# A change to a kernel

A Trainium2 kernel in Tile. Each change is traced through the code before it is run; then its result is given, and at the end why.

## The inputs

From the reference program:

~~~python
D_MODEL = 1024
BATCH = 1
SEQ = 1024
DEPTH = 2
CTX_LEN = 256
GRID_W = 64
CHUNK = 64
EPS = 1e-6
MLSTM_HEAD_DIM = 128
MLSTM_WIDTH = D_MODEL // 2
MLSTM_HEADS = MLSTM_WIDTH // MLSTM_HEAD_DIM
S5_WIDTH = D_MODEL - MLSTM_WIDTH
S5_GROUP = 16
S5_GROUPS = S5_WIDTH // S5_GROUP
S5_STATE = 64
GDN_HEAD_DIM = 128
GDN_WIDTH = D_MODEL
GDN_HEADS = GDN_WIDTH // GDN_HEAD_DIM
FFN_HIDDEN = ((8 * D_MODEL + 3 * 256 - 1) // (3 * 256)) * 256
EVEN_IN = 4 * MLSTM_WIDTH + 4 * MLSTM_HEADS + S5_WIDTH
ODD_IN = 4 * GDN_WIDTH + 4 * GDN_HEADS
kernel_name = "hybrid_mlstm_s5_gdn_prefix_dit"
~~~

The reference program's inputs, by name, type and shape:

~~~text
x: float32 [1, 1024, 1024]
c: float32 [1, 1024]
ctx: float32 [1, 256, 1024]
c_ctx: float32 [1024]
ada_w: float32 [2, 1024, 6144]
ada_b: float32 [2, 6144]
norm1_w: float32 [2, 1024]
norm2_w: float32 [2, 1024]
ffn_w1: float32 [2, 1024, 2816]
ffn_w3: float32 [2, 1024, 2816]
ffn_w2: float32 [2, 2816, 1024]
final_norm_w: float32 [1024]
ev_w_in: float32 [1, 1024, 2576]
ev_i_bias: float32 [1, 2, 4]
ev_f_bias: float32 [1, 2, 4]
ev_head_norm_w: float32 [1, 512]
ev_lam_re: float32 [1, 2, 32, 64]
ev_lam_im: float32 [1, 2, 32, 64]
ev_log_dt: float32 [1, 2, 32]
ev_b_re: float32 [1, 2, 32, 64, 16]
ev_b_im: float32 [1, 2, 32, 64, 16]
ev_c_re: float32 [1, 2, 32, 16, 64]
ev_c_im: float32 [1, 2, 32, 16, 64]
ev_d: float32 [1, 512]
ev_w_glu: float32 [1, 512, 1024]
ev_w_out: float32 [1, 1024, 1024]
od_w_in: float32 [1, 1024, 4128]
od_conv_w: float32 [1, 3, 3, 1, 3072]
od_a_log: float32 [1, 2, 8]
od_dt_bias: float32 [1, 2, 8]
od_head_norm_w: float32 [1, 1024]
od_w_out: float32 [1, 1024, 1024]
~~~

## The kernel

This version passes the check below. Parts that the changes do not touch are left out, as marked.

~~~python
from contextlib import ExitStack
import concourse.bass as bass
import concourse.tile as tile
from concourse import mybir
F32 = mybir.dt.float32
F32R = mybir.dt.float32r
BF16 = mybir.dt.bfloat16
I32 = mybir.dt.int32
AF = mybir.ActivationFunctionType
ALU = mybir.AluOpType
AX = mybir.AxisListType
PSUM = bass.MemoryType.PSUM
DRAM = bass.MemoryType.DRAM
P = 128
D = 1024
KB = D // P
NCTX = 256
NLAT = 1024
T = NCTX + NLAT
NCH = T // P
CHUNKS = [(0, 256), (256, 512), (768, 512)]
EPS = 1e-6
BIG = -1.0e30
# ... lines 24 to 29 stand in the diff
        self.tc = tc
        self.nc = tc.nc
        self.ins = ins
        self.out = out
        self.dumps = dumps or {}
        self.stop = stop
# ... lines 36 to 38 left out
    def pool(self, name, bufs=1, space=None, st=None, other=False):
        if other:
            self.tc.swap_default_side()
            try:
                return self.pool(name, bufs, space, st)
            finally:
                self.tc.swap_default_side()
        kw = {} if space is None else {"space": space}
        if space is not DRAM:
            kw["reuse_waits"] = "tile"
        return (st or self.ctx).enter_context(self.tc.tile_pool(name=name, bufs=bufs, **kw))
    def tri(self, out, fill_keep, fill_else, base, chan, step, op):
        nc = self.nc
        nc.gpsimd.memset(out, fill_keep)
        nc.gpsimd.affine_select(out=out, in_=out, pattern=[[step, out.shape[-1]]], compare_op=op,
                                fill=fill_else, base=base, channel_multiplier=chan)
    def constants(self):
        nc, c = self.nc, self.const
        self.ident = c.tile([P, P], F32, name="ident")
# ... lines 58 to 68 left out
        for _ in range(iters):
# ... lines 70 to 72 left out
    def load_w(self, w, r0, kb, c0, n=P, scale=None, pool=None):
        nc = self.nc
        raw = self.wraw.tile([P, KB * P], F32, name="w_raw")[:, :kb * n].rearrange("p (k n) -> p k n", n=n)
# ... lines 76 to 86 left out
    def mm3(self, ps, lhs, rhs, first, last):
        (lh, ll), (rh, rl) = lhs, rhs
        mm = self.nc.tensor.matmul
        mm(ps, lh, rh, start=first, stop=False)
        mm(ps, lh, rl, start=False, stop=False)
        mm(ps, ll, rh, start=False, stop=last)
    def dense(self, w, rhs, kb, n, c0=0, order=None, mid=0):
# ... lines 94 to 99 left out
    def cond_prepare(self):
        nc, ins = self.nc, self.ins
        with self.tc.tile_pool(name="cp", bufs=1) as cp:
# ... lines 103 to 121 left out
            nr = cp.tile([64, P], F32, name="n_rows")
# ... lines 123 to 136 left out
        for _ in self.cond_steps(i, m):
# ... lines 138 to 152 left out
        pt = self.psm.tile([P, 512], F32, name="a_pt", tag="pm")
# ... lines 154 to 157 left out
        bias = self.adab[:, i, m * 8:(m + 1) * 8].rearrange("p (j h) -> p j h", h=2).unsqueeze(3)
# ... lines 159 to 168 left out
    def norm_rstd(self, ssum_cols, n, scale=1.0 / D):
        nc = self.nc
        v = self.small.tile([P, 16], F32, name="nv")
        nc.vector.tensor_scalar(out=v[:, :n], in0=ssum_cols, scalar1=scale, scalar2=EPS, op0=ALU.mult, op1=ALU.add)
        y = self.small.tile([P, 16], F32, name="ny")
        self.rsqrt(y[:, :n], v[:, :n], self.small, [P, n])
        return y[:, :n]
# ... lines 176 to 189 left out
        sq = self.ntmp.tile([P, 512], F32, name="ntmp")[:, :n]
# ... lines 191 to 204 left out
    def norm_part(self, i, s, ci, o, n, hs, rstd=None):
# ... lines 206 to 231 left out
        for _ in range(n):
# ... lines 233 to 235 left out
        for _ in self.side:
# ... lines 237 to 240 left out
        return self.tc.manual_schedule(engines={e.PE, e.Activation, e.DVE, e.Pool})
# ... lines 242 to 258 left out
        for ci, (t0, n) in enumerate(CHUNKS):
# ... lines 260 to 276 left out
    FWD = list(range(NCH))
    BWD = [1, 0] + list(range(NCH - 1, 1, -1))
    def even_consts(self):
# ... lines 280 to 287 left out
        self.identb = c.tile([P, P], BF16, name="identb")
        nc.vector.tensor_copy(self.identb, self.ident)
        self.maskb = []
        for r in range(2):
            f = self.small.tile([P, P], F32, name="mk_f")
            nc.gpsimd.memset(f, 0.0)
            nc.gpsimd.affine_select(out=f, in_=f, pattern=[[1 - 2 * r, P]], compare_op=ALU.is_ge,
                                    fill=BIG, base=0, channel_multiplier=2 * r - 1)
# ... lines 296 to 298 left out
    def onehot(self, out, row):
        nc = self.nc
        nc.gpsimd.memset(out, 0.0)
        nc.gpsimd.affine_select(out=out, in_=out, pattern=[[0, out.shape[-1]]], compare_op=ALU.not_equal,
                                fill=1.0, base=-row, channel_multiplier=1)
# ... lines 304 to 313 left out
    def mlstm_gates(self, hs, gk):
        nc, ins = self.nc, self.ins
        tmp = ExitStack()
        gp = self.pool("mgt", 1, st=tmp)
        w_in = ins["ev_w_in"][0]
        raw = gp.tile([P, KB, 16], F32, name="wg_raw")
# ... lines 320 to 329 left out
        bias = gp.tile([P, 1], F32, name="g_bias")
# ... lines 331 to 335 left out
        for ci, (t0, n) in enumerate(CHUNKS):
# ... lines 337 to 339 left out
        for c0 in range(0, NCH, 4):
# ... lines 341 to 362 left out
        bcol = gk.tile(S, F32, name="g_b")
# ... lines 364 to 378 left out
        for c0 in range(0, NCH, 4):
            k = min(4, NCH - c0)
            pt = self.psm.tile([P, 512], F32, name="g_pt", tag="pm")
            for c in range(k):
                nc.tensor.transpose(pt[:64, c * P:(c + 1) * P], bp[:, c0 + c].rearrange("p r x -> p (r x)"), self.ident)
            nc.scalar.copy(out=brow[:, c0 * P:(c0 + k) * P], in_=pt[:64, :k * P])
        d0 = gp.tile([64, NCH, P], F32, name="g_d0")
# ... lines 386 to 389 left out
        nc.vector.tensor_copy(d0[32:64, 2:9, P - 1], ftr[32:64, 3:10])
        d0f = d0.rearrange("p c t -> p (c t)")
        mrow = gp.tile([64, T], F32, name="g_mrow")
        sc = nc.vector.tensor_tensor_scan
        sc(out=mrow[0:32], data0=d0f[0:32], data1=brow[0:32], initial=0.0, op0=ALU.add, op1=ALU.max)
        cr = slice(NCTX - 1, None, -1)
# ... lines 396 to 405 stand in the diff
            pt = self.psm.tile([P, 512], F32, name="g_pt", tag="pm")
            for c in range(k):
                nc.tensor.transpose(pt[:, c * 64:(c + 1) * 64], mrow[:, (c0 + c) * P:(c0 + c + 1) * P], self.ident[:64, :64])
            for r in range(2):
                nc.vector.tensor_copy(mt[:, r, c0:c0 + k], pt[:, :k * 64].rearrange("p (c r x) -> p c r x", r=2, x=32)[:, :, r, 0:4])
        psm = self.psm.tile([P, 512], F32, name="g_psm", tag="pm")
        eh = gp.tile([P, 2, P], F32, name="g_eh")
        self.onehot(eh[:, 0], P - 1)
        self.onehot(eh[:, 1], 0)
        for r in range(2):
            nc.tensor.matmul(psm[:, 40 * r:40 * r + 40], eh[:, r], mt[:, r].rearrange("p c h -> p (c h)"), start=True, stop=True)
        ml = gp.tile(S, F32, name="g_ml")
        nc.vector.tensor_copy(ml.rearrange("p r c h -> p (r c h)"), psm[:, :80])
        mo = gp.tile(S, F32, name="g_mo")
        nc.vector.tensor_tensor(out=mo, in0=ml, in1=Ft, op=ALU.add)
        mi = gp.tile(S, F32, name="g_mi")
        for r in range(2):
            self.shift_chunks(mi[:, r], mo[:, r], r)
        ex = gk.tile([P, 4, 2, NCH, 4], F32, name="g_ex")
        nc.vector.tensor_tensor(out=ex[:, 0], in0=mi, in1=mt, op=ALU.subtract)
        nc.vector.scalar_tensor_tensor(out=ex[:, 1].rearrange("p r c h -> p (r c h)"), in0=F.rearrange("p r c h -> p (r c h)"),
                                       scalar=-1.0, in1=mt.rearrange("p r c h -> p (r c h)"), op0=ALU.mult, op1=ALU.subtract)
        nc.vector.tensor_tensor(out=ex[:, 2], in0=bcol, in1=ml, op=ALU.subtract)
        nc.vector.tensor_tensor(out=ex[:, 3], in0=mi, in1=ml, op=ALU.subtract)
# ... lines 430 to 448 stand in the diff
        for c0, k in ((0, 4), (6, 4), (4, 2)):
            pt = self.psd.tile([P, 512], F32, name="k_pt", tag="pd")
            for c in range(k):
                nc.tensor.transpose(pt[:, c * P:(c + 1) * P], kT[:, (c0 + c) * P:(c0 + c + 1) * P], self.ident)
            for r in range(2):
                nc.vector.tensor_tensor(out=kd[r][:, c0:c0 + k], in0=pt[:, :k * P].rearrange("p (c d) -> p c d", d=P),
                                        in1=self.g_kw[:, r, c0:c0 + k, h:h + 1].to_broadcast([P, k, P]), op=ALU.mult)
            pv = self.psd.tile([P, 512], F32, name="v_pt", tag="pd")
            for c in range(k):
                nc.tensor.transpose(pv[:, c * P:(c + 1) * P], vT[:, (c0 + c) * P:(c0 + c + 1) * P], self.ident)
            nc.scalar.copy(out=vx[:, c0:c0 + k, 0:P], in_=pv[:, :k * P].rearrange("p (c d) -> p c d", d=P))
            yield
        cs = t["cs"] = [dp.tile([P, NCH, 130], F32, name=f"cs{r}") for r in range(2)]
        for i in range(NCH - 1):
            for r, order in enumerate((self.FWD, self.BWD)):
                c, nx = order[i], order[i + 1]
                pc = self.psd.tile([P, 512], F32, name="c_ps", tag="pd")
                nc.tensor.matmul(pc[:, :129], kd[r][:, c], vx[:, c, 0:129], start=True, stop=True)
                if i == 0:
                    nc.vector.tensor_copy(cs[r][:, nx, 0:129], pc[:, :129])
                else:
                    nc.vector.scalar_tensor_tensor(out=cs[r][:, nx, 0:129], in0=cs[r][:, c, 0:129],
# ... lines 471 to 563 stand in the diff
        self.s5k = k = self.pool("s5q", 1, st=st, other=True)
        with ExitStack() as s1:
            p = self.pool("s5p", 1, st=s1, other=True)
            rows = p.tile([96, P], F32, name="s5_rows")
            ld = p.tile([32, 2], F32, name="s5_ld")
# ... lines 569 to 571 left out
            nc.vector.tensor_copy(rows[64:96].rearrange("p (j n) -> p j n", j=2), ld.unsqueeze(2).to_broadcast([32, 2, 64]))
            pt = self.psm.tile([P, 512], F32, name="s5_pt", tag="pm")
            nc.tensor.transpose(pt[:, :96], rows, self.ident[:96, :96])
# ... lines 575 to 586 left out
            def ts(o, a_, s1_, s2_, o0, o1):
# ... lines 588 to 612 left out
            cs, sn, cq, sq = new("cos"), new("sin"), new("cq"), new("sq")
# ... lines 614 to 655 left out
            den, nr, cr, cim, t1 = new("den"), new("nr"), new("cr"), new("ci"), new("t1")
# ... lines 657 to 695 left out
    def s5_in_matrices(self, st):
# ... lines 697 to 699 left out
        for r in range(2):
            for a0 in range(0, 16, 4):
# ... lines 702 to 704 left out
                ts = slice(0, 8) if r == 0 else slice(7, None, -1)
# ... lines 706 to 721 left out
    def s5_out_matrices(self):
# ... lines 723 to 725 left out
        with ExitStack() as s1:
# ... lines 727 to 735 left out
            for q in range(4):
                for r in range(2):
                    ett = lambda o, a, b, op: nc.vector.tensor_tensor(out=o, in0=a, in1=b, op=op)
                    aa = slice(r * 16 + q * 4, r * 16 + q * 4 + 4)
                    sh = [P, 4, 9, 16]
                    tc_ = slice(0, 9) if r == 0 else slice(8, None, -1)
                    pc_ = lambda t: t[:, tc_, aa].rearrange("p t a -> p a t").unsqueeze(3).to_broadcast(sh)
                    cv = lambda ri: ct[:, ri, r, q * 4:q * 4 + 4].unsqueeze(2).to_broadcast(sh)
                    wc = p.tile([P, 4, 2, 144], F32, name="s5_wc", bufs=2)
                    x1 = p.tile(sh, F32, name="s5_xc", bufs=2)
                    for ri, (b0, b1) in enumerate(((pr, npi), (npi, pr))):
                        o = wc[:, :, ri].rearrange("p a (t q) -> p a t q", q=16)
                        ett(x1, pc_(b0), cv(0), ALU.mult)
# ... lines 749 to 759 stand in the diff
                        for ri in range(2):
                            nc.tensor.matmul(pk[32 * a4:32 * a4 + 32, :P], bz[:, ri, r * 16 + q * 4 + a4].rearrange("p j q -> p (j q)"),
                                             wc[:, a4, ri, k0:k0 + P], start=(ri == 0), stop=(ri == 1), tile_position=(0, 32 * a4))
                    if r == 0:
                        V.tensor_copy(kt[:, q, 112:240], pk[:, :P])
# ... lines 765 to 769 left out
            tv = self.tt_dr.rearrange("(b g) p s x -> (g p) b s x", b=4)
            for i in range(8):
                nc.sync.dma_start(out=tv[:, :, i], in_=kt[:, :, 16 * i:16 * i + P])
    def s5_inputs(self, hs, mp):
        nc = self.nc
        w_in = self.ins["ev_w_in"][0]
        self.u_dr = self.dr.tile([512, 8, self.C5], F32, name="u_dr")
        for ub in range(4):
            w = self.load_w(w_in, 0, KB, 2064 + ub * P)
            for ci, (t0, n) in enumerate(CHUNKS):
                ps = self.dense(w, lambda k: (hs[ci][0][:, k], hs[ci][1][:, k]), KB, n)
                ut = mp.tile([P, 512], F32, name="mp_t")[:, :n].rearrange("p (s c) -> p s c", s=8)
                nc.scalar.copy(out=ut[:, ::-1], in_=ps.rearrange("p (c s) -> p s c", s=8))
                nc.sync.dma_start(out=self.u_dr[ub * P:(ub + 1) * P, :, t0 // 8:(t0 + n) // 8], in_=ut)
    def s5_u(self, pool, a0, n):
        u = pool.tile([P, n, self.C5], F32, name="s5_uu")
        self.nc.sync.dma_start(out=u, in_=self.u_dr[32 * a0:32 * a0 + 16 * n].rearrange("(g p) s c -> (p s) g c", p=16))
        return u
    def s5_states(self, st):
# ... lines 789 to 795 stand in the diff
        for a in range(16):
            if a % 4 == 0:
                u4 = self.s5_u(ld, a, 8)
            u = u4[:, 2 * (a % 4):2 * (a % 4) + 2]
            wb = ld.tile([P, 2, 2, P], F32, name="s5_wb")
            nc.sync.dma_start(out=wb, in_=self.wb_dr[a])
            for r in range(2):
                ps = self.psm.tile([P, 512], F32, name="s5_ps", tag="pm")
                for ri in range(2):
                    for j in range(2):
                        nc.tensor.matmul(ps[64 * j:64 * j + 64, ri * C:(ri + 1) * C], wb[:, r, ri, 64 * j:64 * j + 64], u[:, j],
                                         start=True, stop=True)
                src = ps[:, :2 * C].rearrange("p (i c) -> p i c", i=2)
                if r == 0:
                    nc.scalar.copy(out=bst[:, :, a, 0, 1:1 + C], in_=src)
                else:
                    nc.scalar.copy(out=bst[:, :, a, 1, 0:32], in_=src[:, :, 0:32])
                    nc.scalar.copy(out=bst[:, :, a, 1, 33:33 + C - 32], in_=src[:, :, 32:C])
        s5l.close()
        sl = lambda f, b, rev=False: bass.AP(bst.tensor, bst.offset + f + (16 * 2 * 162 if rev else 0),
                                             [bst.ap[0], [-16 * 2 * 162 if rev else 16 * 2 * 162, 2], [324, 16], [162 + b - f, 2]])
        fslot = lambda i: i + 1
        bslot = lambda i: 31 - i if i < 32 else 160 - (i - 32)
        tp = self.pool("s5t", 2, st=st, other=True)
        for i in range(1, C):
            f0, b0, f1, b1 = fslot(i - 1), bslot(i - 1), fslot(i), bslot(i)
            t1 = tp.tile([P, 2, 16, 2], F32, name="s5_t1")
            t2 = tp.tile([P, 2, 16, 2], F32, name="s5_t2")
            nc.vector.tensor_tensor(out=t1, in0=self.a_re, in1=sl(f0, b0), op=ALU.mult)
            nc.vector.tensor_tensor(out=t2, in0=self.a_im, in1=sl(f0, b0, True), op=ALU.mult)
# ... lines 826 to 869 stand in the diff
        self.cond_unit(0, 0)
        self.cond_unit(0, 1)
        hs = []
        nc = self.nc
        for ci, (t0, n) in enumerate(CHUNKS):
            rstd = self.norm_rstd(self.ssq[:, t0 // P:(t0 + n) // P], n // P)
            hs.append(self.acts(ci))
            for _ in self.norm_part(0, 0, ci, 0, n, hs[ci], rstd):
                pass
            nc.sync.dma_start(out=self.x_dr[:, :, t0:t0 + n].rearrange("k p t -> p k t"), in_=self.x[ci])
        return hs
    def mlstm_project(self, hs, mp, cond):
        nc = self.nc
        w_in = self.ins["ev_w_in"][0]
        self.p_dr = self.dr.tile([16, P, T], F32, name="p_dr")
        for h in range(4):
            for i, (f, sc) in ((1, (AF.Copy, 128.0 ** -0.5)), (2, (AF.Copy, 1.0)), (0, (AF.Copy, 1.0)), (3, (AF.Tanh, 0.5))):
                w = self.load_w(w_in, 0, KB, i * 512 + h * P)
                for ci, (t0, n) in enumerate(CHUNKS):
                    ps = self.dense(w, lambda k: (hs[ci][0][:, k], hs[ci][1][:, k]), KB, n)
                    t = mp.tile([P, 512], F32, name="mp_t")[:, :n]
                    nc.scalar.activation(out=t, in_=ps, func=f, scale=sc)
                    nc.sync.dma_start(out=self.p_dr[4 * h + i, :, t0:t0 + n], in_=t)
                for _ in range(2):
                    next(cond, None)
    def s5_glu(self, st):
        nc, C = self.nc, self.C5
        wg = self.ins["ev_w_glu"][0]
        gp = self.pool("glu", 1, st=st)
# ... lines 899 to 910 stand in the diff
            wb = self.load_w(wg, 0, 4, 512 + m * P)
            bo = gq.tile([P, C, 8], F32, name="glu_o")
            for s0, ns in ((0, 3), (3, 3), (6, 2)):
                sl = slice(s0 * C, (s0 + ns) * C)
                rhs = lambda k: (yh[:, k, sl], yl[:, k, sl])
                pg = self.dense(wb, rhs, 4, ns * C)
                th = gq.tile([P, 3 * C], F32, name="glu_t")
                nc.scalar.activation(out=th[:, :ns * C], in_=pg, func=AF.Tanh, scale=0.5)
                pa = self.dense(wa, rhs, 4, ns * C)
                nc.vector.scalar_tensor_tensor(out=bo[:, :, s0:s0 + ns].rearrange("p c s -> p s c"), in0=th[:, :ns * C].rearrange("p (s c) -> p s c", c=C),
                                               scalar=1.0, in1=pa.rearrange("p (s c) -> p s c", c=C), op0=ALU.add, op1=ALU.mult)
                yield
            nc.sync.dma_start(out=self.ydr[4 + m], in_=bo.rearrange("p c s -> p (c s)"))
    def out_proj(self, i, w_out, chunks, st, scale, first, after):
# ... lines 925 to 928 left out
        for ci in chunks:
            t0, n = CHUNKS[ci]
            yh, yl = ys[ci] = self.acts(ci)
            for k in self.late:
                raw = oq.tile([P, 512], F32, name="y_raw")
# ... lines 934 to 941 left out
        for ci in chunks:
            t0, n = CHUNKS[ci]
# ... lines 944 to 967 left out
    def ffn(self, i, chunks, hs, w0, st, cond, unit, after):
        nc, ins = self.nc, self.ins
        w2 = ins["ffn_w2"][i]
        G = 2 if i == 0 else 3
        nt = sum(CHUNKS[ci][1] for ci in chunks)
        gp = self.pool("fg", G + 1, st=st)
        nb = FFN // P
        nw = 8 // G
        wp = self.pool("fw", KB // nw - 2, st=st) if G > 2 else None
        gates = {}
        def up(m, w, mid=0):
            gh = gp.tile([P, nt], F32R, name="g_hi")
            gl = gp.tile([P, nt], F32R, name="g_lo")
            for ci in chunks:
                t0, n = CHUNKS[ci][0] - T + nt, CHUNKS[ci][1]
# ... lines 983 to 995 left out
        def down_block(ms, w, d, c0, ci, o, n):
            t0 = CHUNKS[ci][0] - T + nt + o
# ... lines 998 to 1035 left out
    def layer0(self):
        self.x_dr = self.dr.tile([KB, P, T], F32, name="x_dr")
        self.ydr = self.dr.tile([KB, P, T], F32, name="ydr")
        so = ExitStack()
# ... lines 1040 to 1042 left out
        with ExitStack() as s0:
# ... lines 1044 to 1052 left out
            mp = self.pool("mp", 3, st=s0)
            with ExitStack() as s1:
# ... lines 1055 to 1057 left out
            self.s5_out_matrices()
            sk.close()
            self.s5_states(s5)
            self.araw = self.pool("araw", 2, st=s0)
            self.mlstm_project(hs, mp, self.cond_many([(0, m) for m in range(2, 6)]))
        with ExitStack() as s0:
# ... lines 1064 to 1084 stand in the diff
        self.xp = self.pool("xp", 1, st=xst, other=True)
        self.nacc = self.pool("nacc", 3, st=xst, other=True)
        self.ntmp = self.pool("ntmp", 4, st=xst, other=True)
        self.sums = {}
        self.late = late
        hs, hn = {}, {}
# ... lines 1091 to 1094 left out
        self.order = ExitStack()
        with ExitStack() as s0:
# ... lines 1097 to 1102 left out
    def layer1_norm(self, ci, o, n, hs):
# ... lines 1104 to 1106 left out
        if ci > 0:
            t0 = CHUNKS[ci][0] + o
            self.nc.sync.dma_start(out=self.x_dr[:, :, t0:t0 + n].rearrange("k p t -> p k t"), in_=self.x[ci][:, :, o:o + n])
    LCH = 8
    def odd_consts(self, c):
# ... lines 1112 to 1115 left out
        with ExitStack() as s1:
# ... lines 1117 to 1119 left out
            for b in range(3):
                nc.gpsimd.affine_select(out=f, in_=f, pattern=[[-1, 20], [0, P]], compare_op=ALU.not_equal,
                                        fill=1.0, base=-32 * b, channel_multiplier=1)
            nc.vector.tensor_copy(self.sel3, f)
        m = {}
        def tri(name, parts):
            f = c.tile([P, P], F32, name="m_f", bufs=2)
            nc.gpsimd.memset(f, 1.0)
            for p0, p1, up in parts:
                s = 1 if up else -1
                nc.gpsimd.affine_select(out=f[p0:p1], in_=f[p0:p1], pattern=[[s, P]], compare_op=ALU.is_ge,
                                        fill=0.0, base=-s * p0, channel_multiplier=-s)
# ... lines 1132 to 1136 left out
        parts = [(0, 64, True), (64, P, False)]
# ... lines 1138 to 1153 left out
        V.reciprocal(out=a, in_=a)
# ... lines 1155 to 1164 left out
    def gdn_gates(self, hs, gk):
        nc, ins = self.nc, self.ins
        tmp = ExitStack()
        gp = self.pool("dgt", 1, st=tmp, other=True)
        w_in = ins["od_w_in"][0]
        raw = gp.tile([P, KB, 32], F32, name="dg_raw")
# ... lines 1171 to 1180 left out
        bias = gp.tile([P, 1], F32, name="dg_bias")
# ... lines 1182 to 1185 left out
        for ci, (t0, n) in enumerate(CHUNKS):
# ... lines 1187 to 1190 left out
        for c0 in range(0, NCH, 4):
# ... lines 1192 to 1266 left out
        wc = lambda i: self.wcv[:, blk, i:i + 1]
# ... lines 1268 to 1280 left out
        for t0 in range(0, off + NLAT, 512):
# ... lines 1282 to 1288 left out
        for c0 in range(0, nch, 4):
# ... lines 1290 to 1313 left out
        kT = tp.tile([P, T], F32, name="d_fT", bufs=3)
        self.conv_block(hs, D + h * P, 8 + h, kT, True, qp)
        self.nc.sync.dma_start(out=self.k_dr[h], in_=kT)
        qT = tp.tile([P, NLAT], F32, name="d_qT", bufs=2)
        self.conv_block(hs, h * P, h, qT, False, qp)
        self.gdn_gate(hs, h, qp)
        vT = tp.tile([P, T], F32, name="d_fT", bufs=3)
# ... lines 1321 to 1325 left out
        kT, qT, vT = kqv
# ... lines 1327 to 1330 left out
        for _ in range(Y1):
# ... lines 1332 to 1352 left out
        for _ in range(Y2):
# ... lines 1354 to 1366 left out
        for _ in range(Y3):
            yield
        for c0 in (2, 6):
# ... lines 1370 to 1378 left out
        for _ in range(Y4):
            yield
        for c0, k in ((0, 2), (2, 4), (6, 4)):
# ... lines 1382 to 1465 left out
        for nm, n, src in (("kT", T, self.k_dr[h]), ("vt", T, self.v_dr[h].rearrange("p c d -> p (c d)")), ("kt", T, self.kt_dr[h].rearrange("p c d -> p (c d)")),
                           ("q0", NLAT, self.q_dr[h, 0]), ("q1", NLAT, self.q_dr[h, 1]), ("at0", NLAT, self.at_dr[h, 0].rearrange("p c t -> p (c t)")),
                           ("at1", NLAT, self.at_dr[h, 1].rearrange("p c t -> p (c t)"))):
# ... lines 1469 to 1471 left out
    def gdn_inverse(self, h, t, dp, sp):
        nc = self.nc
        Y = t["Y"] = [dp.tile([P, NCH, P], F32, name=f"e_Y{r}") for r in range(2)]
        flat = lambda a: a.rearrange("p c t -> p (c t)")
        new = lambda nm, k: sp.tile([P, 4, P], F32, name=nm)[:, :k]
        for c0, k in ((0, 2), (6, 4), (2, 4)):
# ... lines 1478 to 1508 left out
        kT, Y = t["kT"], t["Y"]
# ... lines 1510 to 1518 left out
        banks = lambda nm: [self.psm.tile([P, 512], F32, name=nm, tag="pm")[:, :P] for r in range(2)]
# ... lines 1520 to 1541 left out
                ps, Sn = banks("e_ps"), tiles("e_S")
# ... lines 1543 to 1567 left out
        for c0 in (4, 0):
# ... lines 1569 to 1586 left out
        def drive(main, fill):
            while True:
                with self.tc.high_priority(offset=600):
                    if next(main, self_end) is self_end:
                        break
                for f in fill:
                    next(f, None)
            for f in fill:
                for _ in f:
                    pass
# ... lines 1597 to 1599 left out
        for _ in self.gdn_inverse(0, t, dp, sp):
# ... lines 1601 to 1610 left out
        for _ in last[0]:
            pass
    def layer1(self):
        nc, dr = self.nc, self.dr
# ... lines 1615 to 1683 left out
        rstd = self.norm_rstd(self.norm_sums((ci, o), n), n // P)
# ... lines 1685 to 1718 left out
~~~

## The check

Each version is built for the chip and then run in the instruction-level simulator with its race detector on. The run must end, and the outputs must be finite and agree with the reference within bounds. A version can fail by a data race, a semaphore race, a deadlock, NaN or inf, wrong values, a read of memory that it has not written, or a refusal by the build. The simulator fills memory that was never written with NaN and refuses most reads of bytes that still belong to an earlier tile. Tile gives a tile its slot at its first write; tiles of one tag take their slots in the order in which the code first writes them, while other ready work may be reordered; a deadlock over slots is found when the kernel is built. The race detector takes semaphore waits and drains, with what follows from them, as order. Queue order serves between TensorE's matmuls and transposes, except in the row-tile case below; on another engine it does not order a compute instruction's write after an earlier compute instruction's read, whatever the distance. It also counts as data races, when nothing orders them, two engines on one PSUM bank and 32-partition quadrant, reads included; two matmuls from different row tiles of one tiling mode into one bank and quadrant; and two Pool instructions in which different Q7 cores both read or both write the same 16 partitions, the cores being counted from each operand's start partition. A wait on an engine's compute instruction covers its earlier compute instructions. Most reads of SBUF or PSUM bytes last written under another tensor's name are refused, padding included.

## Change 1, to the kernel above

~~~diff
--- before.py
+++ after.py
@@ -24,6 +24,7 @@
 FFN = 2816
 HP = 400
 Y1, Y2, Y3, Y4, Y5 = 3, 4, 3, 1, 2
+N1, N2, N3 = 85, 30, 60
 self_end = object()
 class Kernel:
     def __init__(self, tc, ins, out, dumps=None, stop=None):
@@ -396,10 +397,16 @@
         sc(out=mrow[32:64, cr], data0=d0f[32:64, cr], data1=brow[32:64, cr], initial=0.0, op0=ALU.add, op1=ALU.max)
         lr = slice(T - 1, NCTX - 1, -1)
         sc(out=mrow[32:64, lr], data0=d0f[32:64, lr], data1=brow[32:64, lr], initial=mrow[32:64, 0:1], op0=ALU.add, op1=ALU.max)
-        nm = gk.tile([P, T], F32, name="g_nm")
-        nc.vector.memset(nm[64:128], 0.0)
-        nc.vector.tensor_scalar(out=nm[0:64], in0=mrow, scalar1=-1.0, scalar2=None, op0=ALU.mult)
-        self.negm = nm
+        n1 = gk.tile([P, T], BF16, name="g_n1")
+        n2 = gk.tile([64, T], BF16, name="g_n2")
+        nr = gp.tile([64, T], F32, name="g_nr")
+        nd = gp.tile([64, T], BF16, name="g_nd")
+        nc.vector.tensor_scalar(out=n1[0:64], in0=mrow, scalar1=-1.0, scalar2=None, op0=ALU.mult)
+        nc.vector.scalar_tensor_tensor(out=nr, in0=mrow, scalar=-1.0, in1=n1[0:64], op0=ALU.mult, op1=ALU.subtract)
+        nc.vector.tensor_copy(nd, nr)
+        nc.vector.tensor_tensor(out=n2, in0=nr, in1=nd, op=ALU.subtract)
+        nc.sync.dma_start(out=n1[64:128], in_=nd)
+        self.negm = n1, n2
         mt = gp.tile(S, F32, name="g_mt")
         for c0 in range(0, NCH, 8):
             k = min(8, NCH - c0)
@@ -430,19 +437,27 @@
         nc.scalar.activation(out=ex, in_=ex, func=AF.Exp)
         self.g_b = bcol
         self.g_ainter, self.g_em, self.g_kw, self.g_alpha = (ex[:, i] for i in range(4))
-        self.sel = gk.tile([P, 8, P], F32, name="g_sel")
+        self.sel = gk.tile([P, 8, P], BF16, name="g_sel")
         for r in range(2):
             for h in range(4):
-                self.onehot(self.sel[:, r * 4 + h], 32 * r + h)
+                f = gp.tile([P, P], F32, name="g_self", bufs=2)
+                nc.gpsimd.memset(f, 0.0)
+                for b in range(2):
+                    nc.gpsimd.affine_select(out=f, in_=f, pattern=[[0, P]], compare_op=ALU.not_equal, fill=1.0,
+                                            base=-(64 * b + 32 * r + h), channel_multiplier=1)
+                nc.gpsimd.tensor_copy(self.sel[:, r * 4 + h], f)
         tmp.close()
+    GROUPS = [(h, c0, k) for h in range(4) for c0, k in ((4, 4), (0, 4), (8, 2))]
+    def mlstm_load(self, h, t, dp, wp):
+        nc = self.nc
+        for nm, i, p in (("vT", 2, wp), ("kT", 1, dp), ("qT", 0, dp)):
+            t[nm] = p.tile([P, T], F32, name=nm)
+            nc.sync.dma_start(out=t[nm], in_=self.p_dr[4 * h + i])
+        t["so"] = dp.tile([P, T], F32, name="so")
+        nc.sync.dma_start(out=t["so"], in_=self.p_dr[4 * h + 3])
     def mlstm_states(self, h, t, dp, wp):
         nc = self.nc
-        for nm, i in (("kT", 1), ("qT", 0)):
-            t[nm] = dp.tile([P, T], F32, name=nm)
-            nc.sync.dma_start(out=t[nm], in_=self.p_dr[4 * h + i])
-        vT = wp.tile([P, T], F32, name="vT")
-        nc.sync.dma_start(out=vT, in_=self.p_dr[4 * h + 2])
-        kT = t["kT"]
+        kT, vT = t["kT"], t["vT"]
         vx = t["vx"] = dp.tile([P, NCH, 130], F32, name="vx")
         nc.gpsimd.memset(vx[:, :, 128:130], 1.0)
         kd = [wp.tile([P, NCH, P], F32, name=f"kd{r}") for r in range(2)]
@@ -471,93 +486,126 @@
                                                    scalar=self.g_alpha[:, r, c, h:h + 1], in1=pc[:, :129],
                                                    op0=ALU.mult, op1=ALU.add)
             yield
-    def mlstm_outputs(self, h, t, wp, sp):
-        nc = self.nc
-        kT, qT, vx, cs = t["kT"], t["qT"], t["vx"], t["cs"]
-        so = wp.tile([P, T], F32, name="so")
-        nc.sync.dma_start(out=so, in_=self.p_dr[4 * h + 3])
-        for c0, k in ((4, 4), (8, 2), (0, 4)):
-            pst = self.psm.tile([P, 512], F32, name="s_ps", tag="pm")
+    def mlstm_weights(self, g, t, u, sp):
+        nc = self.nc
+        h, c0, k = g
+        pst = self.psm.tile([P, 512], F32, name="s_ps", tag="pm")
+        for c in range(k):
+            sl = slice((c0 + c) * P, (c0 + c + 1) * P)
+            nc.tensor.matmul(pst[:, c * P:(c + 1) * P], t["kT"][:, sl], t["qT"][:, sl], start=True, stop=True)
+        sst = sp.tile([P, 512], F32, name="sst")
+        nc.scalar.copy(out=sst[:, :k * P], in_=pst[:, :k * P])
+        yield
+        u["e"] = []
+        sl = slice(c0 * P, (c0 + k) * P)
+        for r in range(2):
+            pe = self.psm.tile([P, 512], F32, name="e_ps", tag="pm")
+            sel = self.sel[:, r * 4 + h]
+            nc.tensor.matmul(pe[:, :k * P], sel, self.negm[0][:, sl], start=True, stop=False)
+            nc.tensor.matmul(pe[:, :k * P], sel[0:64], self.negm[1][:, sl], start=False, stop=False)
+            nc.tensor.matmul(pe[:, :k * P], self.identb, self.maskb[r][:, :k].rearrange("p c t -> p (c t)"), start=False, stop=True)
+            e = sp.tile([P, 512], F32, name=f"e_sb{r}")
             for c in range(k):
-                sl = slice((c0 + c) * P, (c0 + c + 1) * P)
-                nc.tensor.matmul(pst[:, c * P:(c + 1) * P], kT[:, sl], qT[:, sl], start=True, stop=True)
-            sst = sp.tile([P, 512], F32, name="sst")
-            nc.scalar.copy(out=sst[:, :k * P], in_=pst[:, :k * P])
-            hsum = sp.tile([P, 4, P], F32, name="hsum")[:, :k]
-            es = []
-            for r in range(2):
-                pe = self.psm.tile([P, 512], F32, name="e_ps", tag="pm")
-                nc.tensor.matmul(pe[:, :k * P], self.sel[:, r * 4 + h], self.negm[:, c0 * P:(c0 + k) * P], start=True, stop=False)
-                nc.tensor.matmul(pe[:, :k * P], self.identb, self.maskb[r][:, :k].rearrange("p c t -> p (c t)"), start=False, stop=True)
-                e = sp.tile([P, 512], F32, name=f"e_sb{r}")
-                for c in range(k):
-                    nc.scalar.activation(out=e[:, c * P:(c + 1) * P], in_=pe[:, c * P:(c + 1) * P], func=AF.Exp,
-                                         bias=self.g_b[:, r, c0 + c, h:h + 1])
-                nc.gpsimd.tensor_tensor(out=e[:, :k * P], in0=e[:, :k * P], in1=sst[:, :k * P], op=ALU.mult)
-                es.append(e)
+                nc.scalar.activation(out=e[:, c * P:(c + 1) * P], in_=pe[:, c * P:(c + 1) * P], func=AF.Exp,
+                                     bias=self.g_b[:, r, c0 + c, h:h + 1])
+            nc.gpsimd.tensor_tensor(out=e[:, :k * P], in0=e[:, :k * P], in1=sst[:, :k * P], op=ALU.mult)
+            u["e"].append(e)
+            yield
+    def mlstm_heads(self, g, t, u, sp):
+        nc = self.nc
+        h, c0, k = g
+        qT, vx, cs = t["qT"], t["vx"], t["cs"]
+        hsum = u["h"] = sp.tile([P, 4, P], F32, name="hsum")[:, :k]
+        zs = [sp.tile([P, 4, 130], F32, name=f"z{r}") for r in range(2)]
+        for r in range(2):
+            z = zs[r]
+            for c in range(k):
+                cc = c0 + c
+                pz = self.psm.tile([P, 512], F32, name="z_ps", tag="pm")
+                inter = cc != (0, 1)[r]
+                if inter:
+                    nc.tensor.matmul(pz[:, 256:385], qT[:, cc * P:(cc + 1) * P], cs[r][:, cc, 0:129], start=True, stop=True)
+                nc.tensor.matmul(pz[:, :129], u["e"][r][:, c * P:(c + 1) * P], vx[:, cc, 0:129], start=True, stop=True)
+                nc.scalar.copy(out=z[:, c, 0:129], in_=pz[:, :129])
+                if inter:
+                    nc.vector.scalar_tensor_tensor(out=z[:, c, 0:129], in0=pz[:, 256:385],
+                                                   scalar=self.g_ainter[:, r, cc, h:h + 1], in1=z[:, c, 0:129],
+                                                   op0=ALU.mult, op1=ALU.add)
+                if c % 2 == 1:
+                    yield
+            den = sp.tile([P, 4], F32, name="den")[:, :k]
+            dz = z[:, :k, 128]
+            nc.vector.scalar_tensor_tensor(out=den, in0=dz, scalar=-1.0, in1=dz, op0=ALU.mult, op1=ALU.max)
+            nc.vector.tensor_tensor(out=den, in0=den, in1=self.g_em[:, r, c0:c0 + k, h], op=ALU.max)
+            nc.vector.reciprocal(out=den, in_=den)
+            zz = z[:, :k, 0:P]
+            nc.gpsimd.tensor_tensor(out=hsum if r == 0 else zz, in0=zz, in1=den.unsqueeze(2).to_broadcast([P, k, P]), op=ALU.mult)
+            if r == 1:
+                nc.gpsimd.tensor_tensor(out=hsum, in0=hsum, in1=zz, op=ALU.add)
+        ss = sp.tile([P, 4], F32, name="hss")[:, :k]
+        sq = sp.tile([P, P], F32, name="hsq")
+        for c in range(k):
+            nc.scalar.activation(out=sq, in_=hsum[:, c], func=AF.Square, accum_out=ss[:, c:c + 1])
+        rstd = self.norm_rstd(ss, k, 1.0 / P)
+        nc.vector.tensor_tensor(out=hsum, in0=hsum, in1=rstd.unsqueeze(2).to_broadcast([P, k, P]), op=ALU.mult)
+        yield
+    def mlstm_finish(self, g, t, u):
+        nc = self.nc
+        h, c0, k = g
+        pt = self.psm.tile([P, 512], F32, name="y_pt", tag="pm")
+        for c in range(k):
+            nc.tensor.transpose(pt[:, c * P:(c + 1) * P], u["h"][:, c], self.ident)
+        sl = slice(c0 * P, (c0 + k) * P)
+        so = t["so"]
+        nc.vector.scalar_tensor_tensor(out=so[:, sl], in0=so[:, sl], scalar=1.0, in1=pt[:, :k * P], op0=ALU.add, op1=ALU.mult)
+        nc.sync.dma_start(out=self.ydr[h, :, sl], in_=so[:, sl])
+        yield
+    def mlstm_outputs(self, dp, wp, sp):
+        ts = [{} for _ in range(4)]
+        us = [{} for _ in self.GROUPS]
+        states = iter(())
+        self.mlstm_load(0, ts[0], dp, wp)
+        yield from self.mlstm_states(0, ts[0], dp, wp)
+        n = len(self.GROUPS)
+        for i in range(n + 2):
+            parts = []
+            if 0 < i <= n:
+                g = self.GROUPS[i - 1]
+                parts.append((self.mlstm_heads(g, ts[g[0]], us[i - 1], sp), g[2] + 1))
+            if i < n:
+                g = self.GROUPS[i]
+                parts.append((self.mlstm_weights(g, ts[g[0]], us[i], sp), 3))
+                if i % 3 and g[0] < 3:
+                    parts.append((self.take(states, 6), 6))
+            yield from self.merge(parts)
+            if i > 1:
+                g = self.GROUPS[i - 2]
+                yield from self.mlstm_finish(g, ts[g[0]], us[i - 2])
+            if i < n and i % 3 == 0 and g[0] < 4:
+                h = self.GROUPS[i][0] + 1
+                if h < 4:
+                    self.mlstm_load(h, ts[h], dp, wp)
+                    states = self.mlstm_states(h, ts[h], dp, wp)
+    @staticmethod
+    def take(gen, n):
+        for _ in range(n):
+            if next(gen, self_end) is self_end:
+                return
+            yield
+    @staticmethod
+    def merge(streams):
+        turns = sorted(((j + 0.5) / n, i) for i, (_, n) in enumerate(streams) for j in range(n))
+        for _, i in turns:
+            if next(streams[i][0], self_end) is not self_end:
                 yield
-            zs = [sp.tile([P, 4, 130], F32, name=f"z{r}") for r in range(2)]
-            for r in range(2):
-                z = zs[r]
-                for c in range(k):
-                    cc = c0 + c
-                    pz = self.psm.tile([P, 512], F32, name="z_ps", tag="pm")
-                    inter = cc != (0, 1)[r]
-                    if inter:
-                        nc.tensor.matmul(pz[:, 256:385], qT[:, cc * P:(cc + 1) * P], cs[r][:, cc, 0:129], start=True, stop=True)
-                    nc.tensor.matmul(pz[:, :129], es[r][:, c * P:(c + 1) * P], vx[:, cc, 0:129], start=True, stop=True)
-                    nc.scalar.copy(out=z[:, c, 0:129], in_=pz[:, :129])
-                    if inter:
-                        nc.vector.scalar_tensor_tensor(out=z[:, c, 0:129], in0=pz[:, 256:385],
-                                                       scalar=self.g_ainter[:, r, cc, h:h + 1], in1=z[:, c, 0:129],
-                                                       op0=ALU.mult, op1=ALU.add)
-                    if c % 2 == 1:
-                        yield
-                den = sp.tile([P, 4], F32, name="den")[:, :k]
-                dz = z[:, :k, 128]
-                nc.vector.scalar_tensor_tensor(out=den, in0=dz, scalar=-1.0, in1=dz, op0=ALU.mult, op1=ALU.max)
-                nc.vector.tensor_tensor(out=den, in0=den, in1=self.g_em[:, r, c0:c0 + k, h], op=ALU.max)
-                nc.vector.reciprocal(out=den, in_=den)
-                zz = z[:, :k, 0:P]
-                nc.gpsimd.tensor_tensor(out=hsum if r == 0 else zz, in0=zz, in1=den.unsqueeze(2).to_broadcast([P, k, P]), op=ALU.mult)
-                if r == 1:
-                    nc.gpsimd.tensor_tensor(out=hsum, in0=hsum, in1=zz, op=ALU.add)
-            yield
-            ss = sp.tile([P, 4], F32, name="hss")[:, :k]
-            sq = sp.tile([P, P], F32, name="hsq")
-            for c in range(k):
-                nc.scalar.activation(out=sq, in_=hsum[:, c], func=AF.Square, accum_out=ss[:, c:c + 1])
-            rstd = self.norm_rstd(ss, k, 1.0 / P)
-            nc.vector.tensor_tensor(out=hsum, in0=hsum, in1=rstd.unsqueeze(2).to_broadcast([P, k, P]), op=ALU.mult)
-            yield
-            pt = self.psm.tile([P, 512], F32, name="y_pt", tag="pm")
-            for c in range(k):
-                nc.tensor.transpose(pt[:, c * P:(c + 1) * P], hsum[:, c], self.ident)
-            sl = slice(c0 * P, (c0 + k) * P)
-            nc.vector.scalar_tensor_tensor(out=so[:, sl], in0=so[:, sl], scalar=1.0, in1=pt[:, :k * P], op0=ALU.add, op1=ALU.mult)
-            yield
-        nc.sync.dma_start(out=self.ydr[h], in_=so)
-    @staticmethod
-    def drive(streams, fill=()):
-        streams = list(streams)
-        while streams:
-            for g in list(streams) + list(fill):
-                for _ in range(g[1]):
-                    if next(g[0], self_end) is self_end:
-                        if g in streams:
-                            streams.remove(g)
-                        break
-    @staticmethod
-    def slow(gen, n):
-        for _ in gen:
-            for _ in range(n):
-                yield
+        for g, _ in streams:
+            yield from g
     L5 = 8
     C5 = T // 8
     def s5_poles(self, keep, st):
         nc, ins = self.nc, self.ins
         self.wb_dr = self.dr.tile([16, P, 2, 2, P], F32, name="wb_dr")
-        self.wc_dr = self.dr.tile([16, P, 2, 2, P], F32, name="wc_dr")
+        self.wc_dr = self.dr.tile([2, 32, 64, 2, P], F32, name="wc_dr")
         self.tt_dr = self.dr.tile([32, 16, 8, P], F32, name="tt_dr")
         self.a_re = keep.tile([P, 2, 16, 2], F32, name="s5_ar")
         self.a_im = keep.tile([P, 2, 16, 2], F32, name="s5_ai")
@@ -749,11 +797,9 @@
                         ett(o, pc_(b1), cv(1), ALU.mult)
                         ett(o, x1, o, ALU.add if ri == 0 else ALU.subtract)
                     k1 = 16 if r == 0 else 0
-                    wo = p.tile([P, 4, 2, P], F32, name="s5_wo")
                     for ri in range(2):
-                        nc.scalar.copy(out=wo[:, :, ri].rearrange("p a (q t) -> p a t q", t=8),
-                                       in_=wc[:, :, ri, k1:k1 + P].rearrange("p a (t q) -> p a t q", q=16))
-                    nc.sync.dma_start(out=self.wc_dr[q * 4:q * 4 + 4, :, r].rearrange("a p i n -> p a i n"), in_=wo)
+                        nc.sync.dma_start(out=self.wc_dr[ri, q * 8:q * 8 + 8, :, r].rearrange("(a j) n x -> (j n) a x", j=2),
+                                          in_=wc[:, :, ri, k1:k1 + P])
                     pk = self.psm.tile([P, 512], F32, name="s5_pk", tag="pm")
                     for a4 in range(4):
                         k0 = 0 if r == 0 else 16
@@ -789,7 +835,7 @@
         nc, C = self.nc, self.C5
         sp = self.pool("s5s", 1, st=st, other=True)
         bst = self.bst = sp.tile([P, 2, 16, 2, 162], F32, name="bst")
-        nc.gpsimd.memset(bst[:, :, :, 0, 0:1], 0.0)
+        nc.gpsimd.memset(bst[:, :, :, 0, 0:162:161], 0.0)
         nc.gpsimd.memset(bst[:, :, :, 1, 32:33], 0.0)
         s5l = ExitStack()
         ld = self.pool("s5l", 2, st=s5l)
@@ -826,44 +872,43 @@
             nc.vector.tensor_tensor(out=t1, in0=t1, in1=t2, op=ALU.add)
             nc.vector.tensor_tensor(out=sl(f1, b1), in0=t1, in1=sl(f1, b1), op=ALU.add)
         nc.vector.tensor_copy(bst[:, :, :, 1, 161:162], bst[:, :, :, 1, 0:1])
+        sw = self.dr.tile([64, 16 * 2 * 162], F32, name="sw_dr")
+        a, b = (x.rearrange("p a r c -> p (a r c)") for x in (bst[64:128, 0], bst[0:64, 1]))
+        nc.sync.dma_start(out=sw, in_=a)
+        nc.sync.dma_start(out=a, in_=b)
+        nc.sync.dma_start(out=b, in_=sw)
     def s5_outputs(self, st):
         nc, C, bst = self.nc, self.C5, self.bst
-        self.y_dr = self.dr.tile([32, 16, 8, C], F32, name="y5_dr")
-        zp = self.pool("s5z", 1, st=st, other=True)
+        self.y_dr = self.dr.tile([8, 32, 16, C], F32, name="y5_dr")
         zl = self.pool("s5y", 2, st=st, other=True)
-        wz = [zp.tile([P, 2, 2, 2, P], F32, name=f"s5_wz{i}") for i in range(2)]
-        for w in wz:
-            nc.gpsimd.memset(w, 0.0)
         for a in range(16):
             if a % 2 == 0:
                 u4 = self.s5_u(zl, a, 4)
-                t0 = zl.tile([P, 4, P], F32, name="s5_t0")
-                nc.sync.dma_start(out=t0, in_=self.tt_dr[2 * a:2 * a + 4].rearrange("g p s x -> (p s) g x"))
                 t4 = zl.tile([P, 4, P], F32, name="s5_t4")
-                nc.gpsimd.tensor_copy(t4.rearrange("p g (q t) -> p g t q", t=8), t0.rearrange("p g (t q) -> p g t q", q=16))
-            u, tz = (x[:, 2 * (a % 2):2 * (a % 2) + 2] for x in (u4, t4))
-            w = wz[a % 2]
-            for j in range(2):
-                nc.sync.dma_start(out=w[64 * j:64 * j + 64, j], in_=self.wc_dr[a, 64 * j:64 * j + 64])
+                nc.sync.dma_start(out=t4, in_=self.tt_dr[2 * a:2 * a + 4].rearrange("g p s x -> (p s) g x"))
+                w4 = zl.tile([P, 2, 2, 2, P], F32, name="s5_w4")
+                for ri in range(2):
+                    nc.sync.dma_start(out=w4[64 * ri:64 * ri + 64].rearrange("p a j r x -> p (a j) (r x)"),
+                                      in_=self.wc_dr[ri, 2 * a:2 * a + 4].rearrange("g n r x -> n g (r x)"))
             ps = self.psd.tile([P, 512], F32, name="s5_py", tag="pd")
             for j in range(2):
                 o = ps[:, j * C:(j + 1) * C]
                 mm = nc.tensor.matmul
-                mm(o, tz[:, j], u[:, j], start=True, stop=False)
-                for ri in range(2):
-                    mm(o, w[:, j, 0, ri], bst[:, ri, a, 0, 0:C], start=False, stop=False)
-                for ri in range(2):
-                    mm(o[:, 0:32], w[:, j, 1, ri], bst[:, ri, a, 1, 1:33], start=False, stop=False)
-                    mm(o[:, 32:C], w[:, j, 1, ri], bst[:, ri, a, 1, 34:162], start=False, stop=(ri == 1))
+                w = w4[:, a % 2, j]
+                mm(o, t4[:, 2 * (a % 2) + j], u4[:, 2 * (a % 2) + j], start=True, stop=False)
+                mm(o, w[:, 0], bst[:, j, a, 0, 0:C], start=False, stop=False)
+                mm(o[:, 0:32], w[:, 1], bst[:, j, a, 1, 1:33], start=False, stop=False)
+                mm(o[:, 32:C], w[:, 1], bst[:, j, a, 1, 34:162], start=False, stop=True)
             n = 2 * C
             y = ps[:, :n]
-            g1 = zp.tile([P, 2 * C], F32, name="s5_g1", bufs=2)
+            g1 = zl.tile([P, 2 * C], F32, name="s5_g1")
             nc.scalar.activation(out=g1, in_=y, func=AF.Square)
             nc.vector.tensor_scalar(out=g1, in0=g1, scalar1=0.044715, scalar2=1.0, op0=ALU.mult, op1=ALU.add)
             nc.vector.tensor_tensor(out=g1, in0=g1, in1=y, op=ALU.mult)
             nc.scalar.activation(out=g1, in_=g1, func=AF.Tanh, scale=0.7978845608028654)
             nc.vector.scalar_tensor_tensor(out=g1, in0=g1, scalar=1.0, in1=y, op0=ALU.add, op1=ALU.mult)
-            nc.sync.dma_start(out=self.y_dr[2 * a:2 * a + 2].rearrange("j q t c -> (q t) j c"), in_=g1.rearrange("p (j c) -> p j c", j=2))
+            for j in range(2):
+                nc.sync.dma_start(out=self.y_dr[:, 2 * a + j], in_=g1[:, j * C:(j + 1) * C])
             yield
     def entry(self):
         self.load_x()
@@ -899,12 +944,12 @@
         gq = self.pool("gluq", 2, st=st)
         yh = gp.tile([P, 4, 8 * C], F32R, name="glu_h")
         yl = gp.tile([P, 4, 8 * C], F32R, name="glu_l")
-        for k in range(4):
-            for t in (slice(0, 4 * C), slice(4 * C, 8 * C)):
-                raw = gq.tile([P, 4 * C], F32, name="glu_raw")
-                nc.sync.dma_start(out=raw, in_=self.y_dr[8 * k:8 * k + 8].rearrange("g q t c -> (g q) (t c)")[:, t])
-                nc.scalar.activation(out=yh[:, k, t], in_=raw, func=AF.Copy, scale=0.5)
-                nc.vector.scalar_tensor_tensor(out=yl[:, k, t], in0=raw, scalar=0.5, in1=yh[:, k, t].bitcast(F32), op0=ALU.mult, op1=ALU.subtract)
+        for t in range(8):
+            raw = gq.tile([P, 4, C], F32, name="glu_raw")
+            nc.sync.dma_start(out=raw, in_=self.y_dr[t].rearrange("(k g) q c -> (g q) k c", k=4))
+            o = slice(t * C, (t + 1) * C)
+            nc.scalar.activation(out=yh[:, :, o], in_=raw, func=AF.Copy, scale=0.5)
+            nc.vector.scalar_tensor_tensor(out=yl[:, :, o], in0=raw, scalar=0.5, in1=yh[:, :, o].bitcast(F32), op0=ALU.mult, op1=ALU.subtract)
             yield
         for m in range(4):
             wa = self.load_w(wg, 0, 4, m * P, scale=0.5)
@@ -1064,21 +1109,22 @@
             dp = self.pool("mh2", 2, st=s0)
             wp = self.pool("mh", 1, st=s0)
             sp = self.pool("mhs", 2, st=s0)
+            heads = self.mlstm_outputs(dp, wp, sp)
             s5out = self.s5_outputs(s5)
-            ts = [{} for _ in range(4)]
-            self.drive([(self.mlstm_states(0, ts[0], dp, wp), 1), (s5out, 1)])
+            self.order = ExitStack()
+            self.order.enter_context(self.tc.manual_schedule(engines={mybir.EngineType.PE}))
+            for _ in self.take(heads, N1):
+                pass
+            for _ in self.merge([(self.take(heads, N2), N2), (s5out, 16)]):
+                pass
             s5.close()
-            glu = self.slow(self.s5_glu(s0), 3)
-            for h in range(4):
-                st = [(self.mlstm_outputs(h, ts[h], wp, sp), 2)]
-                if h < 3:
-                    st.append((self.mlstm_states(h + 1, ts[h + 1], dp, wp), 1))
-                self.drive(st, [(glu, 1)] if h > 0 else [])
-            self.drive([(glu, 1)])
+            for _ in self.merge([(heads, N3), (self.s5_glu(s0), 16)]):
+                pass
+            self.order.close()
         so.close()
         self.hst = ExitStack()
         self.hs = self.out_ffn(0, self.ins["ev_w_out"][0], (0, 1, 2), lambda k: self.hnw[:, k:k + 1] if k < 4 else None,
-                               (0, 1, 2, 4, 5, 6, 7, 3), [(1, m) for m in range(6)], self.layer1_norm)
+                               (0, 1, 2, 3, 4, 5, 6, 7), [(1, m) for m in range(6)], self.layer1_norm)
     def out_ffn(self, i, w_out, chunks, scale, late, cond, after):
         self.hy = self.pool("hy", 1, st=self.hst)
         xst = self.xst = ExitStack()
~~~

### Trace

1. The hunks, in diff order.
   - Constants: `N1, N2, N3 = 85, 30, 60`.
   - `mlstm_gates`: `nm` (F32, 128 rows) becomes `n1` [128,T] BF16, `n2` [64,T] BF16, and temporaries `nr`, `nd`. A DMA fills `n1[64:128]`.
   - `sel` becomes BF16, built through `g_self` with two rows of ones.
   - `mlstm_load`, `mlstm_weights`, `mlstm_heads`, `mlstm_finish`: the old per-head code is cut up. `so` moves from `wp` to `dp`. PSUM tags `pm` and `pd` stay.
   - `mlstm_outputs`, `take`, `merge`: a pipeline over 12 groups.
   - `wc_dr` becomes [2,32,64,2,128], written straight from `wc`.
   - `bst`: memset of columns 0 and 161, then a half swap through `sw_dr`.
   - `s5_outputs`: `wz` gives way to `w4`, K=128 matmuls, and `y_dr` [8,32,16,C].
   - `s5_glu` reads by `t`. `layer0` puts PE under manual order, and the `late` order changes.

2. Split of -m. `n1[0:64]` is -mrow rounded to BF16, `nr` is the remainder, `nd` its BF16, and `n2` what is left. Does `sel` pick all three? `base=-(64 * b + 32 * r + h)` puts ones in rows 32r+h and 64+32r+h. The first matmul sums hi and mid, and `sel[0:64]` with `n2` adds the third part. Three BF16 pieces keep about 24 bits. Rows 64–127 of `n1` are written by the DMA under its own name before use, so the removed memset leaves no gap. The vector inputs all start at partition 0. The K=64 matmul and the K=128 ones are not two row tiles of one mode.

3. `sel` on Pool: memset, two in-place `affine_select`, then a copy, all on the same partitions, each core on its own 16. Tile orders them. `not_equal` keeps everything but the one row that `base` names, so the second pass leaves the first row's ones alone. Closed.

4. Does `mlstm_states` finish in two takes? It yields 3 times in the transpose loop and 9 times in the chunk loop, 12 in all. Trips i=1 and i=2 take 6 each. The twelfth yield follows the last instruction, so head 1 is complete before its weights at i=3. At i=0, `g` is `GROUPS[0]` when the load test reads it. At later trips `g` is a previous group, but `g[0] < 4` holds anyway.

5. Slots in `dp` (2 each). At the end of trip 3 head 2 is loaded. Head 0's `kT` was last read by weights of group 2 in trip 2. Its `qT`, `vx` and `cs` were last read by heads of group 2 in trip 3. Those close. `so` is different: head 0's `so` is still used by finish of group 2 in trip 4, after the head 2 load is written in the code. Does that cycle? The `so` DMA waits for the slot. Finish needs PE transposes, a vector operation and an output DMA. PE work before it in trip 4 needs head 2's `kT` and `vT`, issued before `so`, but not head 2's `so`. Only PE is held to code order here, so the output DMA may pass the waiting load. Head 2's `so` is first read in trip 8. No cycle.

6. Slots in `wp` (1 each): `vT` and `kd` of head h+1 follow the end of states h. In `sp` (2 each): `e_sb` of group i lives through trip i+1 while group i+1 writes the other slot; group i+2 begins in trip i+2. `hsum` of group i is read by finish in trip i+2, next to group i+1's. Group i+2's comes in trip i+3. All fit two.

7. PSUM. Each `pm` and `pd` tile has its reads emitted before its generator's next yield, so manual PE order never places a needed reader's PE predecessor behind a later allocation. `pz` puts two matmuls at columns 256 and 0, each with start, neither accumulating later. Closed.

8. Counts: heads yields 12 + 36 + 52 + 36 + 12 = 148. N1+N2 = 115, leaving 33 against N3 = 60. `merge` tolerates an early end and drains the rest. The s5 generator yields 16, and GLU 8+12=20 against 16 turns, the rest drained.

9. `wc_dr` write: the slice `[ri, q*8:q*8+8, :, r]` is [8,64,128]. j steps 64·256 elements and n 256, so (j n) merges into 128 rows. The source is [128,4,128]. `w4[64*ri:...]` reads [64,4,256] with g=2a+j. Names and shapes agree. The columns stay (t q), and `t4` likewise drops the permutation, so both products land on partition 16t+q.

10. Swap of `bst`: `sw` takes the upper half of index 0, that half takes the lower half of index 1, and that one takes `sw`. Afterwards `bst[:, j]` holds real on rows 0–63 and imaginary on 64–127, as `w4` does. Does the whole-row copy read unwritten bytes? Forward: columns 0 and 161 by memset, 1–160 by copies. Backward: 0–31, 33–160, memset 32, and 161 by `tensor_copy`. Full. Tile tracks the three DMAs' dependencies; the Trainium skill's page on DMA says one queue would not order them, but a completion wait does.

11. s5 accumulation: j=0's group ends before j=1's start, in one bank. By the Trainium skill's PSUM page a later start clears bits only, so j=0's data survives. Four matmuls replace seven, each with K=128.

12. `y_dr[:, 2*a+j]` is [8,16,C] while `g1[:, j*C:(j+1)*C]` is [128,C]. The t step (32·16·C) does not merge with q. Element counts and row-major order agree (16t+q). Whether the builder takes unequal ranks is not settled by the printed lines. If it walks each side by its own pattern, the values are right. The SBUF side as written steps partitions only in dim 0.

13. GLU read: `y_dr[t]` as (g q) k c gives partition 16g+q and block k, matching `yh[:, :, o]` with o = t·C. The same (t c) column order as before reaches `bo`. `ydr[h,:,sl]` is written for every group, 1280 columns per head.

14. Space: `so` adds 5,120 bytes. `sel` saves 2,048. In s5, `wz` and `t0` free 12,288 against 8,192 for `w4`. The gates gain some 9 KiB of temporaries. The total cannot be formed.

15. Weighing: no wrong index, unordered access or slot cycle was found. The riskiest access is the head 2 `so` load, closed by its first reader coming only in trip 8. The open points are the unequal ranks of step 12 and space, both for the build. The forecast is a pass.

Verdict before the run: it passes the check (chance of passing: 69 in 100).

### Result

The version passed the check.

## Why change 1 passed

A near version read memory that it had not written, or went out of bounds:

~~~text
RuntimeError: Attempt to read data for sbuf tensor bst_1888 (id: 266) accessed memory that's potentially conflicting with
  - s5_ang_184 (line 627, 
~~~

From that version to this one:

~~~diff
--- before.py
+++ after.py
@@ -836,5 +836,5 @@
         sp = self.pool("s5s", 1, st=st, other=True)
         bst = self.bst = sp.tile([P, 2, 16, 2, 162], F32, name="bst")
-        nc.gpsimd.memset(bst[:, :, :, 0, 0:1], 0.0)
+        nc.gpsimd.memset(bst[:, :, :, 0, 0:162:161], 0.0)
         nc.gpsimd.memset(bst[:, :, :, 1, 32:33], 0.0)
         s5l = ExitStack()
~~~

The riskiest new access is the half swap at the end of `s5_states`. `a` and `b` flatten whole rows, `p (a r c)`, so the DMA into `sw` reads all 162 columns of `bst[64:128, 0]`, and the next DMA reads all of `bst[0:64, 1]`. In the forward direction the copies write columns 1 to 160 (`1:1 + C`, C = 160). Column 0 came from the old memset, and nothing wrote column 161. The slice `0:162:161` names exactly columns 0 and 161, so the row is full before the swap. The backward direction is full too: 0–31 and 33–160 by copies, 32 by memset, 161 by `tensor_copy`.

The near version differs only in that memset, `0:1` against `0:162:161`. Its message refuses a read of `bst_1888` because bytes there still belong to `s5_ang_184`, an earlier tile. The reading instruction is not named. It is likely the first swap DMA, the earlier of the two whole-row reads, since the printed reads of the forward direction outside the swap stop short of column 161: `0:C`, columns 0 to 159, in the matmuls, and slots up to 160 in the scan.

The kernel before the change left the forward direction's column 161 unwritten as well, but made no whole-row read. The deciding rule, that most reads of bytes still owned by an earlier tile are refused, comes from the check's statement, and the message shows this read among them.

On a chip. No chip run of this version is shown, and a pass in the simulator leaves that open.

The trace in hindsight. The forecast was right. Step 10 decided it: it asked whether the whole-row copy reads unwritten bytes and counted forward "columns 0 and 161 by memset, 1–160 by copies", which recounts correctly, as does the backward list. The last step named the head 2 `so` load as riskiest; the near run points to the `bst` swap instead, which step 10 had already closed. The pass settles the two doubts left open for the build: the unequal ranks of the `y_dr` store in step 12, and the space total that step 14 could not form. Step 7 rested partly on `dense`, whose body is left out.

To carry over. When a change replaces sliced reads of a padded tile by a copy of whole rows, list the writer of every column, padding included, before that copy.
